# A change to a kernel

A Trainium2 kernel in Tile. Each change is traced through the code before it is run; then its result is given, and at the end why.

## The inputs

From the reference program:

~~~python
D_MODEL = 2048
BATCH = 1
SEQ = 512
DEPTH = 1
BRANCH_W = D_MODEL // 2
HEAD_DIM = 128
N_HEADS_A = BRANCH_W // HEAD_DIM
DH_A = HEAD_DIM // 2
DV_A = HEAD_DIM
N_HEADS_B = BRANCH_W // HEAD_DIM
N_KV_B = N_HEADS_B // 4
GROUP_B = N_HEADS_B // N_KV_B
DH_B = HEAD_DIM
ROPE_THETA = 10000.0
GRID_W = 64
Q_BLOCK = 128
EPS = 1e-6
COL_SIZES = (
    N_HEADS_A * 2 * DH_A,
    N_HEADS_A * 2 * DH_A,
    N_HEADS_A * DV_A,
    BRANCH_W,
    N_HEADS_B * DH_B,
    N_KV_B * DH_B,
    N_KV_B * DH_B,
    BRANCH_W,
    D_MODEL,
    D_MODEL,
)
COL_TOTAL = int(sum(COL_SIZES))
SPLIT_POINTS = tuple(int(c) for c in np.cumsum(COL_SIZES)[:-1])
kernel_name = "hybrid_gated_diffattn_axialgqa_block"
_drawn_inputs = setup_inputs
def setup_inputs(seed: int = 0) -> dict:
    key = jax.random.key(seed)
    ks = jax.random.split(key, 16)
    f32 = jnp.float32
    x = jax.random.normal(ks[0], (BATCH, SEQ, D_MODEL), f32)
    norm_g = 1.0 + 0.01 * jax.random.normal(ks[1], (DEPTH, D_MODEL), f32)
    w_in = jax.random.normal(ks[2], (DEPTH, D_MODEL, COL_TOTAL), f32) * D_MODEL ** -0.5
    lambda_q1 = 0.1 * jax.random.normal(ks[3], (DEPTH, DH_A), f32)
    lambda_k1 = 0.1 * jax.random.normal(ks[4], (DEPTH, DH_A), f32)
    lambda_q2 = 0.1 * jax.random.normal(ks[5], (DEPTH, DH_A), f32)
    lambda_k2 = 0.1 * jax.random.normal(ks[6], (DEPTH, DH_A), f32)
    subln_g = 1.0 + 0.01 * jax.random.normal(ks[7], (DEPTH, DV_A), f32)
    q_norm_g = 1.0 + 0.01 * jax.random.normal(ks[8], (DEPTH, DH_B), f32)
    k_norm_g = 1.0 + 0.01 * jax.random.normal(ks[9], (DEPTH, DH_B), f32)
    w_out_a = jax.random.normal(ks[10], (DEPTH, BRANCH_W, D_MODEL), f32) * BRANCH_W ** -0.5
    w_out_b = jax.random.normal(ks[11], (DEPTH, BRANCH_W, D_MODEL), f32) * BRANCH_W ** -0.5
    w_o = jax.random.normal(ks[12], (DEPTH, D_MODEL, D_MODEL), f32) * D_MODEL ** -0.5
    final_g = 1.0 + 0.01 * jax.random.normal(ks[13], (D_MODEL,), f32)
    return {"x": x, "norm_g": norm_g, "w_in": w_in,
            "lambda_q1": lambda_q1, "lambda_k1": lambda_k1,
            "lambda_q2": lambda_q2, "lambda_k2": lambda_k2,
            "subln_g": subln_g, "q_norm_g": q_norm_g, "k_norm_g": k_norm_g,
            "w_out_a": w_out_a, "w_out_b": w_out_b, "w_o": w_o, "final_g": final_g}
def setup_inputs(seed=0):
    import zlib
    import numpy as np
    out = dict(_drawn_inputs(seed))
    spreads = {}
    factors = {'norm_g': 8.0,
     'lambda_q1': 8.0,
     'lambda_k1': 5.961,
     'lambda_q2': 8.0,
     'lambda_k2': 2.728,
     'subln_g': 8.0,
     'q_norm_g': 8.0,
     'k_norm_g': 8.0,
     'final_g': 5.551}
    for name, (base, spread) in spreads.items():
        noise = np.random.default_rng([zlib.crc32(name.encode()), seed]).standard_normal(out[name].shape)
        drawn = base * np.exp(spread * noise) if base else spread * noise
        out[name] = __import__('jax').numpy.asarray(drawn.astype(out[name].dtype))
    for name, factor in factors.items():
        out[name] = (out[name] * factor).astype(out[name].dtype)
    return out
~~~

## The kernel

This version passes the check below. Parts that the changes do not touch are left out, as marked.

~~~python
import math
from contextlib import ExitStack
import numpy as np
import concourse.bass as bass
import concourse.tile as tile
from concourse import mybir
from concourse._compat import with_exitstack
from concourse.masks import make_identity
F32 = mybir.dt.float32
F32R = mybir.dt.float32r
AF = mybir.ActivationFunctionType
ALU = mybir.AluOpType
AX = mybir.AxisListType
P = 128
D = 2048
S = 512
NT = S // P
NK = D // P
BW = 1024
EPS = 1e-6
LAM_INIT = 0.2
GRID_W = 64
O_QA, O_KA, O_VA, O_ZA, O_QB, O_KB, O_VB, O_ZB, O_GA, O_GB = (
    0, 1024, 2048, 3072, 4096, 5120, 5376, 5632, 6656, 8704,
)
COLS = 10752
B_KA, B_QA, B_VA, B_KB, B_VB, B_QB, V_ALL = 0, 8, 16, 24, 26, 28, 36
COLUMN = {
    first + i: c0 + i * P
    for first, n, c0 in ((B_KA, 8, O_KA), (B_QA, 8, O_QA), (B_VA, 8, O_VA), (B_KB, 2, O_KB), (B_VB, 2, O_VB), (B_QB, 8, O_QB))
    for i in range(n)
}
STRASSEN_BLOCKS = [(16, 17, 18, 19), (20, 21, 22, 23), (24, 25, 26, 27), (28, 29, 30, 31)]
FILL_BLOCKS = [(32, 33), (2, 10), (3, 11), (34, 35), (4, 12), (5, 13), (6, 14), (7, 15)]
HEADS = "B0 B1 A0 B2 B3 B4 B5 A1 A2 B6 B7 A3 A4 A5 A6 A7".split()
WIDE = "0125"
FILL_FIRST = 6
FILLS = "141 141 131 131 030 021 032 142 121 350 121 131 332 331 222 232".split()
@with_exitstack
def hybrid_block_kernel(
    ctx: ExitStack,
    tc: tile.TileContext,
    x, norm_g, w_in, lq1, lk1, lq2, lk2, subln_g, q_norm_g, k_norm_g,
    w_out_a, w_out_b, w_o, final_g, cos_a, sin_a, cos_b, sin_b, out,
):
    nc = tc.nc
    const = ctx.enter_context(tc.tile_pool(name="const", bufs=1))
    dram = ctx.enter_context(tc.tile_pool(name="dram", bufs=1, space=bass.MemoryType.DRAM))
    ps_pool = ctx.enter_context(tc.tile_pool(name="ps", bufs=1, space=bass.MemoryType.PSUM))
    banks = {}
    def share_banks(**kw):
        banks.update(kw)
    def bank(kind, shape):
        ring = banks[kind]
        ring.append(ring.pop(0))
        return ps_pool.tile([P, *shape], F32, name=kind, tag=f"bank{ring[-1]}")
    def acc_tile(*shape):
        return bank("acc", shape)
    def aux(*shape):
        return bank("aux", shape or (S,))
    wraw = ctx.enter_context(tc.tile_pool(name="wraw", bufs=1))
    wp = ctx.enter_context(tc.tile_pool(name="wp", bufs=3))
    ident = const.tile([P, P], F32, name="ident")
    make_identity(nc, ident)
    neg_half = const.tile([P, 4], F32, name="neg_half")
    nc.vector.memset(neg_half, -0.5)
    eps_t = const.tile([P, 1], F32, name="eps_t")
    nc.vector.memset(eps_t, EPS)
    sub_g, nlam = (const.tile([P, 1], F32, name=n) for n in ("sub_g", "nlam"))
    lsum = const.tile([P, 2], F32, name="lsum")
    ones = const.tile([P, P], F32R, name="ones")
    ones_f = const.tile([P, P], F32, name="ones_f")
    nc.vector.memset(ones_f, 1.0 / P)
    nc.vector.tensor_copy(out=ones, in_=ones_f)
    def rsqrt_pool(dst, ss, mul, add, n):
        nc.gpsimd.tensor_scalar(out=dst, in0=ss, scalar1=mul, scalar2=add, op0=ALU.mult, op1=ALU.add)
        nc.gpsimd.tensor_tensor(out=dst, in0=dst, in1=neg_half[:, :n], op=ALU.pow)
    def hi_lo(hi, lo, src):
        nc.scalar.copy(out=hi, in_=src)
        nc.vector.tensor_tensor(out=lo, in0=src, in1=hi.bitcast(F32), op=ALU.subtract)
    slots = [f"w_raw{i}" for i in range(8)]
    turn = [0]
    def raw_tile(slot, shape, dtype=F32):
        return wraw.tile([P, *shape], dtype, name="w_raw", tag=slots[slot])
    def split_w(raw, free=None):
        shape = list(raw.shape)
        if free is None:
            hi = wp.tile(shape, F32R, name="w_hi", tag="w_hi")
            lo = wp.tile(shape, F32R, name="w_lo", tag="w_lo")
        else:
            hi, lo = (raw_tile(free + i, shape[1:], F32R) for i in range(2))
        hi_lo(hi, lo, raw)
        return hi, lo
    def load_w(w, pieces, kc, step):
        raw = raw_tile(turn[0] % 8, (step, sum(n for _, n in pieces)))
        turn[0] += 1
        at = 0
        for c0, n in pieces:
            nc.sync.dma_start(
                out=raw[:, :, at:at + n],
                in_=w[kc * P:(kc + step) * P, c0:c0 + n].rearrange("(k p) n -> p k n", p=P),
            )
            at += n
        return raw
    def stream_steps(w, pieces, nk, natural, act, done, order=None, early=None, halves=False):
        width = sum(n for _, n in pieces)
        step = 1024 // width
        order = order or list(range(0, nk, step))
        cols = width // P
        if natural:
            per = S // width
            units = [(t // per, slice(t % per * width, t % per * width + width), slice(None), (t,),
                      t % per == 0, t % per == per - 1) for t in range(NT)]
        elif halves:
            per = 1
            units = [(c, slice(h * 256, h * 256 + 256), slice(c * P, c * P + P), (h,), h == 0, h == 1)
                     for h in range(2) for c in range(cols)]
        else:
            per = 1
            units = [(c, slice(None), slice(c * P, c * P + P), (), True, True) for c in range(cols)]
        acc = [acc_tile(S) for _ in range(units[-1][0] + 1)]
        group = 2 if halves else 1
        for at in range(0, nk // step, group):
            kcs = order[at:at + group]
            ws = [split_w((early or {}).get(kc) or load_w(w, pieces, kc, step)) for kc in kcs]
            for u in range(2):
                part = units[u * len(units) // 2:(u + 1) * len(units) // 2]
                for kc, (hi, lo) in zip(kcs, ws):
                    for b, place, sl, what, first, last in part:
                        for k in range(step):
                            ah, al = act(kc + k, *what)
                            wh, wl = hi[:, k, sl], lo[:, k, sl]
                            ops = ((ah, wh), (ah, wl), (al, wh)) if natural else ((wh, ah), (wl, ah), (wh, al))
                            for i, (l, r) in enumerate(ops):
                                nc.tensor.matmul(out=acc[b][:, place], lhsT=l, rhs=r,
                                                 start=first and kc == order[0] and k == 0 and i == 0,
                                                 stop=last and kc == order[-1] and k == step - 1 and i == 2)
                        if kc == order[-1] and last:
                            done(b * per, acc[b])
                    yield
    def stream(*args, **kw):
        for _ in stream_steps(*args, **kw):
            pass
    def strassen(w, c_left, c_right, act, natural, tmp, done, tail=None, before={}):
        H = NK // 2
        def load(slot, half, c0):
            tiles = []
            for p in range(2):
                r = raw_tile(slot * 2 + p, (4, 256))
                row = (half * H + p * 4) * P
                nc.sync.dma_start(out=r, in_=w[row:row + 4 * P, c0:c0 + 256].rearrange("(k p) n -> p k n", p=P))
                tiles.append(r)
            return tiles
        def sub(dst, x0, x1):
            for d, u, v in zip(dst, x0, x1):
                nc.vector.tensor_tensor(out=d, in0=u, in1=v, op=ALU.subtract)
        def product(name, b, by_row=False, parts=None):
            if name in before:
                before[name]()
            ps = [acc_tile(256) for _ in range(2)] if by_row else acc_tile(2, 256)
            ah, al = act[name]
            parts = parts or {}
            steps = [(p, u) for p in range(2) for u in range(2)]
            if by_row:
                steps = [(p, u) for u in range(2) for p in range(2)]
            for n, (p, u) in enumerate(steps):
                if p not in parts:
                    parts[p] = split_w(b[p])
                hi, lo = parts[p]
                sl = slice(u * P, (u + 1) * P)
                for k in range(4):
                    kk = p * 4 + k
                    if natural:
                        ops = ((ah[:, kk, sl], hi[:, k, :]), (al[:, kk, sl], hi[:, k, :]),
                               (ah[:, kk, sl], lo[:, k, :]))
                    else:
                        ops = ((hi[:, k, sl], ah[:, kk, :]), (hi[:, k, sl], al[:, kk, :]),
                               (lo[:, k, sl], ah[:, kk, :]))
                    for i, (l, r) in enumerate(ops):
                        nc.tensor.matmul(out=ps[u] if by_row else ps[:, u, :], lhsT=l, rhs=r,
                                         start=n % (2 if by_row else 4) == 0 and k == 0 and i == 0,
                                         stop=n % 2 == 1 and (by_row or n == 3) and k == 3 and i == 2)
            return ps
        def plus(dst, ps, sb):
            nc.vector.tensor_tensor(out=dst, in0=ps, in1=sb, op=ALU.add)
            return dst
        b11 = load(0, 0, c_left)
        b21 = load(2, 1, c_left)
        b12 = load(1, 0, c_right)
        b22 = load(3, 1, c_right)
        p1 = product("a11", b11)
        u = tmp()
        nc.scalar.copy(out=u, in_=p1)
        p2 = product("a12", b21)
        sub(b11, b12, b11)
        p5 = product("s1", b11)
        done(0, 0, p2, u)
        sub(b11, b22, b11)
        p6 = product("s2", b11)
        plus(u, p6, u)
        t = plus(tmp(), p5, u)
        sub(b12, b22, b12)
        if tail:
            p4 = product("s4", b22)
            tail(u, p5, t)
            done(0, 1, p4, None)
        p3 = product("s3", b12)
        sub(b21, b21, b11)
        if tail:
            parts = {0: split_w(b21[0])}
            parts[1] = split_w(b21[1], 6)
            done(1, 1, p3, None)
            done(1, 0, product("a22", b21, True, parts), None)
        else:
            plus(u, p3, u)
            done(1, 1, p5, u)
            done(0, 1, product("s4", b22), t)
            done(1, 0, product("a22", b21), u)
        o = [slots[2 * i:2 * i + 2] for i in range(4)]
        slots[:] = o[1] + o[0] + o[3] + o[2]
    zg = dram.tile([2 * BW, S], F32, name="zg")
    gg = dram.tile([2 * D, S], F32, name="gg")
    og = dram.tile([2 * BW, S], F32, name="og")
    yg = dram.tile([D, S], F32, name="yg")
    pv = dram.tile([V_ALL, P, NT, P], F32, name="pv")
    def quarter(pool, name):
        return tuple(pool.tile([P, 8, 256], F32R, name=name + e, tag=name + e) for e in "hl")
    xa = ctx.enter_context(tc.tile_pool(name="xa", bufs=1))
    xw = [[xa.tile([P, 2, 8, 256], F32R, name=f"a{k + 1}{e}", tag=f"a{k + 1}{e}") for e in "hl"] for k in range(2)]
    xq = {f"a{t + 1}{k + 1}": tuple(v[:, t] for v in xw[k]) for t in range(2) for k in range(2)}
    def x_act(k, t):
        sl = slice(t % 2 * P, t % 2 * P + P)
        return tuple(v[:, k % 8, sl] for v in xq["a" + str(1 + t // 2) + str(1 + k // 8)])
    written = {}
    def keep_cols(blocks, t0, nt, v):
        for i, b in enumerate(blocks):
            written[b] = written.get(b, 0) + nt
            nc.sync.dma_start(out=pv[b, :, t0:t0 + nt, :], in_=v[:, :, i * P:(i + 1) * P])
    def column_pieces(blocks):
        pieces = []
        for b in blocks:
            if pieces and sum(pieces[-1]) == COLUMN[b]:
                pieces[-1] = (pieces[-1][0], pieces[-1][1] + P)
            else:
                pieces.append((COLUMN[b], P))
        return pieces
    def plain_cols(blocks, place, **kw):
        per = NT // len(blocks)
        def kept(t0, ps):
            o = place()
            nc.scalar.copy(out=o, in_=ps)
            keep_cols(blocks, t0, per, o.rearrange("p (t n) -> p t n", t=per))
        return stream_steps(w_in, column_pieces(blocks), NK, True, x_act, kept, **kw)
    def plain_rows(blocks, place, **kw):
        def kept(c, ps):
            o = place()
            nc.scalar.copy(out=o, in_=ps)
            written[blocks[c]] = NT
            nc.sync.dma_start(out=pv[blocks[c]].rearrange("p t n -> p (t n)"), in_=o)
        def act(k, half=None):
            return tuple(v[:, :, k % 8, :] if half is None else v[:, half, k % 8, :] for v in xw[k // 8])
        return stream_steps(w_in, column_pieces(blocks), NK, False, act, kept, **kw)
    share_banks(acc=[0, 1, 2, 3], aux=[4, 5, 6, 7])
    with tc.tile_pool(name="xs", bufs=1) as xs:
        for n in ("s1", "s2", "s3"):
            xq[n] = quarter(xs, n)
        sq = xs.tile([P, D], F32, name="sq", tag="s4h")
        with tc.tile_pool(name="xn", bufs=1) as xn:
            grow = xn.tile([NK, P], F32, name="grow")
            nc.sync.dma_start(out=grow, in_=norm_g.rearrange("o (c p) -> (o c) p", p=P))
            xt = xn.tile([P, NT, D], F32, name="xt")
            first = {}
            for t in range(NT):
                for i in range(2):
                    c = slice(i * (D // 2), (i + 1) * (D // 2))
                    nc.sync.dma_start(out=xt[:, t, c], in_=x[t * P:(t + 1) * P, c])
                if t == 1:
                    blocks = [B_KA, B_KA + 1, B_QA, B_QA + 1]
                    first = {kc: load_w(w_in, column_pieces(blocks), kc, 2) for kc in (0, 8)}
            gn = xn.tile([P, NK], F32, name="gn")
            ps = aux()
            nc.tensor.transpose(out=ps[:, :NK], in_=grow, identity=ident[:NK, :NK])
            nc.vector.tensor_copy(out=gn, in_=ps[:, :NK])
            for t in range(NT):
                ss = xn.tile([P, 2], F32, name="ss", tag="ss", bufs=4)
                for i in range(2):
                    c = slice(i * (D // 2), (i + 1) * (D // 2))
                    nc.scalar.activation(out=sq[:, c], in_=xt[:, t, c], func=AF.Square, accum_out=ss[:, i:i + 1])
                r = xn.tile([P, 1], F32, name="r", tag="r", bufs=4)
                nc.gpsimd.tensor_tensor(out=r, in0=ss[:, 0:1], in1=ss[:, 1:2], op=ALU.add)
                rsqrt_pool(r, r, 1.0 / D, EPS, 1)
                for c in (slice(0, 512), slice(512, 1024)):
                    v = xt[:, t].rearrange("p (k c) -> p k c", k=2)[:, :, c]
                    nc.vector.tensor_scalar(out=v, in0=v, scalar1=r, scalar2=None, op0=ALU.mult)
            xq["s4"] = quarter(xs, "s4")
            def turned_in(kp):
                v = xt.rearrange("p (t j) (k c) -> p t j k c", j=2, k=2)
                return v[:, :, :, :, kp * P:kp * P + 256]
            def x_quarters(kp):
                halves = [slice(0, 1), slice(1, 2)] if kp == 0 else [slice(0, 2)]
                tiles = [(kh, k) for kh in range(2) for k in range(kp, kp + 2)]
                ps = {i: aux(2, 256) for i in tiles}
                for th in halves:
                    for kh, k in tiles:
                        c = kh * 8 + k
                        for t in range(th.start * 2, th.stop * 2):
                            nc.tensor.transpose(out=ps[kh, k][:, t // 2, t % 2 * P:t % 2 * P + P],
                                                in_=xt[:, t, c * P:c * P + P], identity=ident)
                        hi, lo = (v[:, th, k, :] for v in xw[kh])
                        src, g = ps[kh, k][:, th, :], gn[:, c:c + 1]
                        nc.scalar.mul(out=hi, in_=src, mul=g)
                        nc.vector.scalar_tensor_tensor(out=lo, in0=src, scalar=g, in1=hi.bitcast(F32),
                                                       op0=ALU.mult, op1=ALU.subtract)
                for kh, k in tiles:
                    c = kh * 8 + k
                    nc.scalar.mul(out=turned_in(kp)[:, :, k - kp, kh, :], in_=ps[kh, k], mul=gn[:, c:c + 1])
            def x_sums(names):
                for kp in range(0, 8, 2):
                    a11, a12, a21, a22 = (turned_in(kp)[:, t, :, k, :] for t in range(2) for k in range(2))
                    for name in names:
                        dst, u, v, op = {"s1": (a22, a21, a22, ALU.add), "s2": (a22, a22, a11, ALU.subtract),
                                         "s4": (a12, a12, a22, ALU.subtract),
                                         "s3": (a21, a11, a21, ALU.subtract)}[name]
                        nc.vector.tensor_tensor(out=dst, in0=u, in1=v, op=op)
                        hi, lo = (q[:, kp:kp + 2, :] for q in xq[name])
                        hi_lo(hi, lo, dst)
                    yield
            def early():
                return xn.tile([P, 2, 256], F32, name="early", tag="early", bufs=2)
            start = plain_rows(blocks, lambda: early().rearrange("p a b -> p (a b)"), early=first, halves=True,
                               order=[k for kp in range(0, 8, 2) for k in (kp, 8 + kp)])
            sums = x_sums(("s1", "s2"))
            x_quarters(0)
            for kp in range(0, 8, 2):
                for n in range(3 if kp == 6 else 4):
                    next(start)
                    if n == 0 and kp < 6:
                        x_quarters(kp + 2)
                next(sums)
            for _ in start:
                pass
            def project(blocks, tmp, result, **kw):
                def kept(th, ch, ps, sb):
                    v = result(ps)
                    nc.vector.tensor_tensor(out=v, in0=ps, in1=sb, op=ALU.add)
                    if v is not ps:
                        keep_cols(blocks[ch * 2:ch * 2 + 2], th * 2, 2, v)
                strassen(w_in, COLUMN[blocks[0]], COLUMN[blocks[2]], xq, True, tmp, kept, **kw)
            results = []
            def in_xt(ps):
                results.append(ps)
                return ps if len(results) == 1 else xt[:, len(results) % 4, :S].rearrange("p (a b) -> p a b", a=2)
            def late_sums():
                for _ in x_sums(("s4", "s3")):
                    pass
                v = xt[:, 1, :S].rearrange("p (a b) -> p a b", a=2)
                nc.scalar.copy(out=v, in_=results[0])
                keep_cols(STRASSEN_BLOCKS[0][:2], 0, 2, v)
            project(STRASSEN_BLOCKS[0], early, in_xt, before={"s2": late_sums})
        with tc.tile_pool(name="sp", bufs=6) as sp:
            def tmp():
                return sp.tile([P, 2, 256], F32, name="kept", tag="kept")
            for blocks in STRASSEN_BLOCKS[1:]:
                project(blocks, tmp, lambda ps: tmp())
            nc.sync.dma_start(out=sub_g, in_=subln_g.rearrange("o p -> p o"))
            nc.vector.tensor_scalar(out=sub_g, in0=sub_g, scalar1=LAM_INIT - 1.0, scalar2=None, op0=ALU.mult)
            lam4, lprod = (sp.tile([P, n, 64], F32, name="lam", tag="kept") for n in (4, 2))
            for i, v in enumerate((lq1, lk1, lq2, lk2)):
                nc.sync.dma_start(out=lam4[:, i, :], in_=v.broadcast_to([P, 64]))
            for i in range(2):
                nc.vector.tensor_tensor(out=lprod[:, i, :], in0=lam4[:, 2 * i, :], in1=lam4[:, 2 * i + 1, :], op=ALU.mult)
            nc.vector.tensor_reduce(out=lsum, in_=lprod, axis=AX.X, op=ALU.add)
            nc.scalar.activation(out=lsum, in_=lsum, func=AF.Exp)
            nc.vector.tensor_tensor(out=nlam, in0=lsum[:, 1:2], in1=lsum[:, 0:1], op=ALU.subtract)
            nc.vector.tensor_scalar(out=nlam, in0=nlam, scalar1=-LAM_INIT, scalar2=None, op0=ALU.add)
            for c0, n, func, dst in ((O_ZA, BW, AF.Silu, zg[0:BW]), (O_ZB, BW, AF.Silu, zg[BW:]),
                                     (O_GA, D, AF.Sigmoid, gg[0:D]), (O_GB, D, AF.Sigmoid, gg[D:])):
                for g in range(0, n, S):
                    def gate(th, ch, ps, sb, g=g, func=func, dst=dst):
                        v = tmp()
                        nc.vector.tensor_tensor(out=v, in0=ps, in1=sb, op=ALU.add)
                        nc.scalar.activation(out=v, in_=v, func=func)
                        row = g + ch * 256
                        nc.sync.dma_start(
                            out=dst[row:row + 256, th * 256:th * 256 + 256].rearrange("(c p) t -> p c t", p=P),
                            in_=v)
                    strassen(w_in, c0 + g, c0 + g + 256, xq, False, tmp, gate)
    share_banks(acc=[4, 5], aux=[6, 7, 0, 1, 2, 3])
    ap = ctx.enter_context(ExitStack())
    at = ap.enter_context(tc.tile_pool(name="at", bufs=2))
    atc = ap.enter_context(tc.tile_pool(name="atc", bufs=1))
    tc.keep_in_program_order(nc.scalar.preload_act_table_set("natural_log_exp_and_others"))
    ca, sa = (atc.tile([P, S], F32, name=n) for n in ("ca", "sa"))
    for tl, src in ((ca, cos_a), (sa, sin_a)):
        nc.sync.dma_start(out=tl, in_=src)
    tabs = []
    def b_tables():
        for nm, src in (("q", q_norm_g), ("k", k_norm_g)):
            g = at.tile([P, P], F32, name="g_" + nm, tag="z", bufs=2)
            nc.sync.dma_start(out=g, in_=src.broadcast_to([P, P]))
            tcb = atc.tile([P, NT, P], F32, name=f"tc_{nm}")
            tsb = atc.tile([P, NT, P], F32, name=f"ts_{nm}")
            nc.sync.dma_start(out=tcb, in_=cos_b.rearrange("(t p) c -> p t c", p=P))
            nc.sync.dma_start(out=tsb, in_=sin_b.rearrange("(t p) c -> p t c", p=P))
            gv = g.rearrange("p (h r j) -> p h r j", h=2, r=2)
            engine = nc.vector if nm == "q" else nc.gpsimd
            for t in range(NT):
                engine.tensor_tensor(out=tcb[:, t, :], in0=tcb[:, t, :], in1=g, op=ALU.mult)
                ov = tsb[:, t, :].rearrange("p (h r j) -> p h r j", h=2, r=2)
                for r in range(2):
                    engine.tensor_tensor(out=ov[:, :, r, :], in0=ov[:, :, r, :],
                                         in1=gv[:, :, 1 - r, :], op=ALU.mult)
            tabs.append((tcb, tsb))
    def load_rows(src, row, tag, bufs):
        g = at.tile([P, S], F32, name="rows", tag=tag, bufs=bufs)
        nc.sync.dma_start(out=g, in_=src[row * P:(row + 1) * P, :])
        return g
    def load_block(b, n="cols"):
        assert written[b] == NT
        v = at.tile([P, NT, P], F32, name=n, tag="cols", bufs=6)
        nc.sync.dma_start(out=v, in_=pv[b])
        return v
    def load_roped(b):
        assert written[b] == NT
        src = pv[b].rearrange("p t n -> p (t n)")
        v = at.tile([P, S], F32, name="cols", tag="cols", bufs=6)
        o = at.tile([P, S], F32, name="other", tag="rope2", bufs=2)
        nc.sync.dma_start(out=v, in_=src)
        for i in range(0, P, 32):
            j = i ^ 32
            nc.sync.dma_start(out=o[i:i + 32], in_=src[j:j + 32])
        nc.vector.tensor_tensor(out=o, in0=o, in1=sa, op=ALU.mult)
        nc.vector.tensor_tensor(out=v, in0=v, in1=ca, op=ALU.mult)
        nc.vector.tensor_tensor(out=v, in0=v, in1=o, op=ALU.add)
        return v
    def scale_rows(v, r, light):
        if light:
            nc.scalar.mul(out=v, in_=v, mul=r)
        else:
            nc.vector.tensor_scalar(out=v, in0=v, scalar1=r, scalar2=None, op0=ALU.mult)
    def rope_b(v, tab, mul, add):
        sq = at.tile([P, P], F32, name="bsq", tag="bsq", bufs=1)
        ss = at.tile([P, NT], F32, name="ssb", tag="ssb", bufs=4)
        for t in range(NT):
            nc.scalar.activation(out=sq, in_=v[:, t, :], func=AF.Square, accum_out=ss[:, t:t + 1])
        rsqrt_pool(ss, ss, mul, add, NT)
        t2 = at.tile([P, NT, P], F32, name="rope2", tag="rope2", bufs=2)
        tcb, tsb = tab
# ... lines 449 to 452 left out
        nc.vector.tensor_tensor(out=v, in0=v, in1=tcb, op=ALU.mult)
        nc.vector.tensor_tensor(out=v, in0=v, in1=t2, op=ALU.add)
        return ss
    def softmax_exp(sps, e, ssum, scale=1.0):
        nmax = at.tile([P, 1], F32, name="nmax", tag="nmax", bufs=4)
        nc.vector.tensor_reduce(out=nmax, in_=sps, axis=AX.X, op=ALU.max, negate=True)
        if scale != 1.0:
            nc.vector.tensor_tensor(out=nmax, in0=nmax, in1=scale, op=ALU.mult)
        nc.scalar.activation(out=e, in_=sps, func=AF.Exp, bias=nmax, scale=scale, accum_out=ssum)
    def p_tile():
        return at.tile([P, S], F32, name="p", tag="p", bufs=4)
    def turned(v):
        tp = aux()
        for t in range(NT):
            nc.tensor.transpose(out=tp[:, t * P:(t + 1) * P], in_=v[:, t, :], identity=ident)
        return tp
    def split_block(b, pool, name):
        v = load_block(b, name)
        h, l = (pool.tile([P, NT, P], F32R, name=name + e, tag=name + e, bufs=1) for e in "hl")
        hi_lo(h, l, v)
        return h, l
    class Head:
        def double(self):
            pass
        def turn_p(self):
            self.pt = []
            for j in range(NT):
                tp = aux()
                for i in range(NT):
                    nc.tensor.transpose(out=tp[:, i * P:(i + 1) * P],
                                        in_=self.p[i][:, j * P:(j + 1) * P], identity=ident)
                ph = at.tile([P, S], F32R, name="ph", tag="ph", bufs=4)
                pl = at.tile([P, S], F32R, name="pl", tag="pl", bufs=4)
                hi_lo(ph, pl, tp)
                self.pt.append((ph, pl))
        def attend(self):
            o = aux()
            vh, vl = self.v
            for j, (ph, pl) in enumerate(self.pt):
                for i, (l, r) in enumerate(((vh[:, j], ph), (vl[:, j], ph), (vh[:, j], pl))):
                    nc.tensor.matmul(out=o, lhsT=l, rhs=r, start=j == 0 and i == 0,
                                     stop=j == NT - 1 and i == 2)
            return o
    class HeadA(Head):
        def __init__(self, hd):
            self.hd = hd
        def prepare(self):
            self.k, self.q = load_roped(B_KA + self.hd), load_roped(B_QA + self.hd)
        def double(self):
            self.kd = [at.tile([P, S], F32, name="kd", tag="kd", bufs=2) for _ in range(2)]
            for half in range(2):
                for d in range(2):
                    nc.sync.dma_start(out=self.kd[half][d * 64:d * 64 + 64], in_=self.k[half * 64:half * 64 + 64])
        def turn(self):
            q = self.q
            self.ops = []
            for half in range(2):
                src, oth = slice(half * 64, half * 64 + 64), slice(64 - half * 64, P - half * 64)
                kh = at.tile([P, S], F32R, name="kh", tag="kh")
                kl = at.tile([P, S], F32R, name="kl", tag="kl")
                hi_lo(kh, kl, self.kd[half])
                qs = at.tile([P, S], F32R, name="qs", tag="qs")
                nc.scalar.mul(out=qs[src], in_=q[src], mul=0.125)
                nc.vector.scalar_tensor_tensor(out=qs[oth], in0=q[src], scalar=0.125,
                                               in1=qs[src].bitcast(F32), op0=ALU.mult, op1=ALU.subtract)
                self.ops.append((qs, kh, kl))
            self.v = split_block(B_VA + self.hd, at, "va")
            self.z = load_rows(zg, self.hd, "z", 2)
            self.p = []
        def scores(self, i):
            sl = slice(i * P, (i + 1) * P)
            ssum = at.tile([P, 2], F32, name="ssum", tag="ssum")
            es = []
            for half in range(2):
# ... lines 527 to 530 left out
                e = p_tile() if half == 0 else at.tile([P, S], F32, name="e2", tag="e2")
                softmax_exp(sp, e, ssum[:, half:half + 1])
                es.append(e)
            rs = at.tile([P, 2], F32, name="rs", tag="rs")
# ... lines 535 to 540 left out
        def finish(self):
            ops = self.attend()
            self.o = at.tile([P, S], F32, name="o", tag="o", bufs=1)
            sq = at.tile([P, S], F32, name="osq", tag="y0", bufs=1)
            nc.scalar.activation(out=sq, in_=ops, func=AF.Square)
            nc.scalar.copy(out=self.o, in_=ops)
            self.sq = [at.tile([P, S], F32R, name="sq" + e, tag="sq" + e, bufs=1) for e in "hl"]
            hi_lo(*self.sq, sq)
        def norm(self):
# ... lines 550 to 552 left out
            y0 = at.tile([P, S], F32, name="y0", tag="y0", bufs=1)
            nc.scalar.activation(out=y0, in_=ms, func=AF.Ln, bias=eps_t)
            nc.scalar.activation(out=y0, in_=y0, func=AF.Exp, scale=-0.5)
            y1 = at.tile([P, S], F32, name="y1", tag="sqh", bufs=1)
# ... lines 557 to 563 left out
    class HeadB(Head):
        def __init__(self, hd):
            self.hd, self.light = hd, str(hd) in WIDE
        def prepare(self):
            self.q = load_block(B_QB + self.hd)
            if not tabs:
                b_tables()
            self.r = rope_b(self.q, tabs[0], 1.0, P * EPS)
            g = self.hd // 4
            if g not in kv:
                kv[g] = load_block(B_KB + g)
                r = rope_b(kv[g], tabs[1], 1.0 / P, EPS)
                for t in range(NT):
                    scale_rows(kv[g][:, t, :], r[:, t:t + 1], False)
        def turn(self):
            g = self.hd // 4
            if not isinstance(kv[g], tuple):
                k = tuple(atc.tile([P, S], F32R, name="kb" + e, tag="kb" + e) for e in "hl")
                hi_lo(*k, turned(kv[g]))
                kv[g] = k, split_block(B_VB + g, atc, "vb")
            self.k, self.v = kv[g]
            self.qt = at.tile([P, S], F32R, name="qh", tag="kh"), at.tile([P, S], F32R, name="ql", tag="kl")
            hi_lo(*self.qt, turned(self.q))
            self.z = load_rows(zg, 8 + self.hd, "z", 2)
            self.p = []
        def scores(self, i):
# ... lines 590 to 595 left out
            ssum = at.tile([P, 2], F32, name="ssum", tag="ssum")
            softmax_exp(sp, e, ssum[:, 0:1], self.r[:, i:i + 1])
            rs = at.tile([P, 2], F32, name="rs", tag="rs")
# ... lines 599 to 601 left out
        def finish(self):
            o = self.attend()
            nc.vector.tensor_tensor(out=self.z, in0=o, in1=self.z, op=ALU.mult)
            keep_og(8 + self.hd, self.z)
        def norm(self):
            pass
    ogq, kept_og, split_og = {}, set(), set()
    def og_tiles(half):
        ogq[half] = tuple(xa.tile([P, 8, S], F32R, name=f"og{half}{e}", tag=f"a{half + 1}{e}") for e in "hl")
    def og_act(k):
        return tuple(v[:, k % 8, :] for v in ogq[k // 8])
    def keep_og(k, v):
        if k // 8 in ogq:
            hi_lo(*og_act(k), v)
            split_og.add(k)
        else:
            nc.sync.dma_start(out=og[k * P:(k + 1) * P, :], in_=v)
            kept_og.add(k)
    def og_split(most=2 * BW):
        for k in sorted(kept_og - split_og):
            if most and k // 8 in ogq:
                hi_lo(*og_act(k), load_rows(og, k, "z", 2))
                split_og.add(k)
                most -= 1
    def fill_steps(blocks, **kw):
        def place():
            return at.tile([P, S], F32, name="kq", tag="kq")
        return (plain_rows if blocks[0] < B_VA else plain_cols)(blocks, place, **kw)
    def fillers():
        for blocks in FILL_BLOCKS[:-1]:
# ... lines 632 to 639 left out
            def yb_done(c, ps, n=n):
                j = c * 8 + n
                g = load_rows(gg, NK + j, "kq", 2)
                nc.vector.tensor_tensor(out=g, in0=ps, in1=g, op=ALU.mult)
                nc.sync.dma_start(out=yg[j * P:(j + 1) * P, :], in_=g)
# ... lines 645 to 653 left out
    def fill(n):
        for _ in range(n):
            next(filler, None)
# ... lines 657 to 691 left out
    share_banks(acc=list(banks["aux"] + banks["acc"]), aux=[])
    mp = ctx.enter_context(tc.tile_pool(name="mp", bufs=1))
    mq = {n: quarter(mp, n) for n in ("a11", "a12", "a22", "s1", "s2")}
    for n, e in (("s3", "h"), ("s4", "l")):
        m = xa.tile([P, 2, 8, 256], F32R, name="m" + n, tag="a2" + e)
        mq[n] = m[:, 0], m[:, 1]
    with tc.tile_pool(name="ya", bufs=1) as yp:
        def row(src, j, tag):
            g = yp.tile([P, S], F32, name="rows", tag=tag, bufs=2)
            nc.sync.dma_start(out=g, in_=src[j * P:(j + 1) * P, :])
            return g
        for n in range(4):
            mg = yp.tile([P, 4, S], F32, name="mg", tag="mg")
            def ya_done(c, ps, n=n, mg=mg):
                j = c // 2 * 8 + n * 2 + c % 2
                g = row(gg, j, "g")
                yb = row(yg, j, "yb")
                with tc.high_priority() if n == 3 else ExitStack():
                    nc.vector.tensor_tensor(out=g, in0=ps, in1=g, op=ALU.mult)
                    nc.vector.tensor_tensor(out=mg[:, c, :], in0=g, in1=yb, op=ALU.add)
# ... lines 712 to 715 left out
            s = yp.tile([P, 2, 256], F32, name="ms", tag="ms")
            s3 = yp.tile([P, 2, 256], F32, name="ms3", tag="ms3")
# ... lines 718 to 720 left out
            def put(name, b=b, m_sums=m_sums):
                src, first = m_sums[name]
                if first:
                    o, u, v, op = first
                    nc.vector.tensor_tensor(out=o, in0=u, in1=v, op=op)
                hi_lo(mq[name][0][:, b, :], mq[name][1][:, b, :], src)
# ... lines 727 to 729 left out
        xr = [xa.tile([P, 2, D], F32, name="xr" + e, tag="a1" + e) for e in "hl"]
        for t in range(NT):
            nc.sync.dma_start(out=xr[t // 2][:, t % 2, :], in_=x[t * P:(t + 1) * P, :])
        ssf = const.tile([P, NT, 8], F32, name="ssf")
        gained = []
        def residual(th, ch, ps, sb, n, junk=None):
            c = slice(n * S + ch * 256, n * S + ch * 256 + 256)
            v = xr[th][:, :, c]
            for r in (sb, ps):
                if r is not None:
                    nc.vector.tensor_tensor(out=v, in0=r, in1=v, op=ALU.add)
            i = n * 2 + (ch + th) % 2
            for u in range(2):
                nc.scalar.activation(out=ps[:, u, :] if junk is None else junk, in_=v[:, u, :], func=AF.Square,
                                     accum_out=ssf[:, th * 2 + u, i:i + 1])
            return th, c
        def o_first(th, ch, ps, sb):
            gained.append(residual(th, ch, ps, sb, 0))
        def y_tmp():
            y_turn.append(1)
            return yp.tile([P, 2, 256], F32, name="ytmp", tag=("g", "yb")[len(y_turn) % 2], bufs=2)
        y_turn = []
        strassen(w_o, 0, 256, mq, True, y_tmp, o_first, before={k: (lambda k=k: put(k)) for k in m_sums})
    fp = ctx.enter_context(tc.tile_pool(name="fp", bufs=1))
    gf = fp.tile([P, D], F32, name="gf")
    nc.sync.dma_start(out=gf, in_=final_g.broadcast_to([P, D]))
    def gain(th, c):
        for u in range(2):
            v = xr[th][:, u, c]
            nc.gpsimd.tensor_tensor(out=v, in0=v, in1=gf[:, c], op=ALU.mult)
    for v in gained:
        gain(*v)
    def o_tmp():
        return fp.tile([P, 2, 256], F32, name="otmp", tag="otmp", bufs=4)
    part = fp.tile([P, NT], F32, name="part")
    def finish_rows(th, ch, ps, sb):
        c = slice(3 * S + ch * 256, 3 * S + ch * 256 + 256)
        rows = [(th * 2 + u, xr[th][:, u, :], ps[u] if isinstance(ps, list) else ps[:, u, :]) for u in range(2)]
        def added(t, v, p):
            nc.vector.tensor_tensor(out=v[:, c], in0=p, in1=v[:, c], op=ALU.add)
        def squares(t, v, p):
            junk = fp.tile([P, 256], F32, name="junk", tag="junk", bufs=2)
            nc.scalar.activation(out=junk, in_=v[:, c], func=AF.Square, accum_out=ssf[:, t, 7:8])
        def factor(t):
            r = fp.tile([P, 1], F32, name="fr", tag="fr", bufs=2)
            nc.gpsimd.tensor_scalar(out=r, in0=ssf[:, t, 7:8], scalar1=1.0 / D, scalar2=part[:, t:t + 1],
                                    op0=ALU.mult, op1=ALU.add)
            nc.gpsimd.tensor_tensor(out=r, in0=r, in1=neg_half[:, :1], op=ALU.pow)
            return r
        def last_gain(v, r):
            nc.vector.scalar_tensor_tensor(out=v[:, c], in0=v[:, c], scalar=r, in1=gf[:, c],
                                           op0=ALU.mult, op1=ALU.mult)
        cut = 768
        def scaled(v, r):
            nc.scalar.mul(out=v[:, :cut], in_=v[:, :cut], mul=r)
            nc.vector.tensor_scalar(out=v[:, cut:c.start], in0=v[:, cut:c.start], scalar1=r, scalar2=None, op0=ALU.mult)
        def stored(t, v, r):
            if c.stop < D:
                nc.vector.tensor_scalar(out=v[:, c.stop:], in0=v[:, c.stop:], scalar1=r, scalar2=None, op0=ALU.mult)
            for a, b in ((0, cut), (cut, D)):
                nc.sync.dma_start(out=out[t * P:(t + 1) * P, a:b], in_=v[:, a:b])
        with tc.manual_schedule(engines={mybir.EngineType.DVE, mybir.EngineType.Activation}):
# ... lines 792 to 802 left out
            else:
# ... lines 804 to 815 left out
                stored(t1, v1, r1)
    def tail(u, p5, t):
        left, right = slice(3 * S, 3 * S + 256), slice(3 * S + 256, D)
        for th, c, r in ((1, right, p5), (0, right, t), (1, right, u), (1, left, u)):
            w = xr[th][:, :, c]
            nc.vector.tensor_tensor(out=w, in0=r, in1=w, op=ALU.add)
    for n in range(1, 4):
        def o_done(th, ch, ps, sb, n=n):
# ... lines 824 to 826 left out
            junk = fp.tile([P, 256], F32, name="junk", tag="junk", bufs=2) if n == 3 else None
# ... lines 828 to 837 left out
def _tables():
    f = np.float32
    def angles(pos, dim):
        inv = (f(1.0) / (f(10000.0) ** (np.arange(0, dim, 2, dtype=f) / f(dim)))).astype(f)
        return pos.astype(f)[:, None] * inv[None, :]
    def pair(a):
        c, s = np.cos(a).astype(f), np.sin(a).astype(f)
        return np.concatenate([c, c], 1), np.concatenate([-s, s], 1)
# ... lines 846 to 849 left out
    return {"cos_a": np.tile(ca.T, (2, 1)), "sin_a": np.tile(sa.T, (2, 1)), "cos_b": np.concatenate([cr, cc], 1),
            "sin_b": np.concatenate([sr, sc], 1)}
_SHAPES = {
# ... lines 853 to 856 left out
def kernel(**inputs):
# ... lines 858 to 863 left out
    for name, a in {**given, **_tables()}.items():
        a = np.ascontiguousarray(a)
        arrays[f"in_{name}_dram"] = a
        args.append(nc.dram_tensor(f"in_{name}_dram", a.shape, mybir.dt.from_np(a.dtype), kind="ExternalInput").ap())
    o = nc.dram_tensor("out_dram", (S, D), F32, kind="ExternalOutput").ap()
# ... lines 869 to 873 left out
~~~

## The check

Each version is built for the chip and then run in the instruction-level simulator with its race detector on. The run must end, and the outputs must be finite and agree with the reference within bounds. A version can fail by a data race, a semaphore race, a deadlock, NaN or inf, wrong values, a read of memory that it has not written, or a refusal by the build. The simulator fills memory that was never written with NaN and refuses most reads of bytes that still belong to an earlier tile. Tile gives a tile its slot at its first write; tiles of one tag take their slots in the order in which the code first writes them, while other ready work may be reordered; a deadlock over slots is found when the kernel is built.

## Change 1, to the kernel above

~~~diff
--- before.py
+++ after.py
@@ -30,7 +30,8 @@
     for first, n, c0 in ((B_KA, 8, O_KA), (B_QA, 8, O_QA), (B_VA, 8, O_VA), (B_KB, 2, O_KB), (B_VB, 2, O_VB), (B_QB, 8, O_QB))
     for i in range(n)
 }
-STRASSEN_BLOCKS = [(16, 17, 18, 19), (20, 21, 22, 23), (24, 25, 26, 27), (28, 29, 30, 31)]
+STRASSEN_BLOCKS = [(16, 17, 18, 19), (28, 29, 30, 31)]
+WIDE_BLOCKS = [tuple(range(20, 28))]
 FILL_BLOCKS = [(32, 33), (2, 10), (3, 11), (34, 35), (4, 12), (5, 13), (6, 14), (7, 15)]
 HEADS = "B0 B1 A0 B2 B3 B4 B5 A1 A2 B6 B7 A3 A4 A5 A6 A7".split()
 WIDE = "0125"
@@ -46,14 +47,19 @@
     nc = tc.nc
     const = ctx.enter_context(tc.tile_pool(name="const", bufs=1))
     dram = ctx.enter_context(tc.tile_pool(name="dram", bufs=1, space=bass.MemoryType.DRAM))
-    ps_pool = ctx.enter_context(tc.tile_pool(name="ps", bufs=1, space=bass.MemoryType.PSUM))
+    ps_pools = ctx.enter_context(ExitStack())
     banks = {}
+    def new_banks(unit):
+        ps_pools.close()
+        banks["pool"] = unit, ps_pools.enter_context(
+            tc.tile_pool(name="ps_" + unit, bufs=1, space=bass.MemoryType.PSUM))
     def share_banks(**kw):
         banks.update(kw)
     def bank(kind, shape):
         ring = banks[kind]
         ring.append(ring.pop(0))
-        return ps_pool.tile([P, *shape], F32, name=kind, tag=f"bank{ring[-1]}")
+        unit, pool = banks["pool"]
+        return pool.tile([P, *shape], F32, name=kind, tag=f"{unit}{ring[-1]}")
     def acc_tile(*shape):
         return bank("acc", shape)
     def aux(*shape):
@@ -85,8 +91,7 @@
     def split_w(raw, free=None):
         shape = list(raw.shape)
         if free is None:
-            hi = wp.tile(shape, F32R, name="w_hi", tag="w_hi")
-            lo = wp.tile(shape, F32R, name="w_lo", tag="w_lo")
+            hi, lo = (wp.tile(shape, F32R, name=n, tag=n) for n in ("w_hi", "w_lo"))
         else:
             hi, lo = (raw_tile(free + i, shape[1:], F32R) for i in range(2))
         hi_lo(hi, lo, raw)
@@ -218,6 +223,75 @@
             done(1, 0, product("a22", b21), u)
         o = [slots[2 * i:2 * i + 2] for i in range(4)]
         slots[:] = o[1] + o[0] + o[3] + o[2]
+    def strassen_wide(w, left, right, act, wide, done, late=False):
+        H = NK // 2
+        def load(q, half, pieces):
+            tiles = []
+            for p in range(4):
+                if q < 2:
+                    r = raw_tile(q * 4 + p, (2, S))
+                else:
+                    r = wide.tile([P, 2, S], F32, name="w_raw", tag=f"w_wide{p}")
+                row, at = (half * H + p * 2) * P, 0
+                for c0, n in pieces:
+                    nc.sync.dma_start(out=r[:, :, at:at + n],
+                                      in_=w[row:row + 2 * P, c0:c0 + n].rearrange("(k p) n -> p k n", p=P))
+                    at += n
+                tiles.append(r)
+            return tiles
+        def sub(dst, x0, x1):
+            for d, u, v in zip(dst, x0, x1):
+                nc.vector.tensor_tensor(out=d, in0=u, in1=v, op=ALU.subtract)
+        def product(name, b):
+            ps = acc_tile(2, S)
+            ah, al = act[name]
+            for p in range(4):
+                hi, lo = split_w(b[p])
+                for u in range(2):
+                    sl = slice(u * P, (u + 1) * P)
+                    for k in range(2):
+                        kk = p * 2 + k
+                        for i, (l, r) in enumerate(((ah, hi), (al, hi), (ah, lo))):
+                            nc.tensor.matmul(out=ps[:, u, :], lhsT=l[:, kk, sl], rhs=r[:, k, :],
+                                             start=kk == 0 and i == 0, stop=kk == H - 1 and i == 2)
+            return ps
+        def tmp(tag):
+            return wide.tile([P, 2, S], F32, name="wide_" + tag, tag="wide_" + tag)
+        def plus(dst, ps, sb):
+            nc.vector.tensor_tensor(out=dst, in0=ps, in1=sb, op=ALU.add)
+            return dst
+        b11, b12 = load(0, 0, left), None
+        if late:
+            b12 = load(1, 0, right)
+        b21 = load(2, 1, left)
+        b12 = b12 or load(1, 0, right)
+        p1 = product("a11", b11)
+        u = tmp("u")
+        nc.scalar.copy(out=u, in_=p1)
+        if not late:
+            p2 = product("a12", b21)
+            b22 = load(2, 1, right)
+        sub(b11, b12, b11)
+        p5 = product("s1", b11)
+        if late:
+            p2 = product("a12", b21)
+            b22 = load(2, 1, right)
+        done(0, 0, plus(tmp("c"), p2, u))
+        sub(b11, b22, b11)
+        p6 = product("s2", b11)
+        plus(u, p6, u)
+        t = plus(tmp("t"), p5, u)
+        sub(b12, b22, b12)
+        p3 = product("s3", b12)
+        b21 = load(1, 1, left)
+        plus(u, p3, u)
+        done(1, 1, plus(tmp("c"), p5, u))
+        if late:
+            ring = banks["acc"]
+            ring[0], ring[1] = ring[1], ring[0]
+        done(0, 1, plus(t, product("s4", b22), t))
+        sub(b21, b21, b11)
+        done(1, 0, plus(u, product("a22", b21), u))
     zg = dram.tile([2 * BW, S], F32, name="zg")
     gg = dram.tile([2 * D, S], F32, name="gg")
     og = dram.tile([2 * BW, S], F32, name="og")
@@ -260,6 +334,7 @@
         def act(k, half=None):
             return tuple(v[:, :, k % 8, :] if half is None else v[:, half, k % 8, :] for v in xw[k // 8])
         return stream_steps(w_in, column_pieces(blocks), NK, False, act, kept, **kw)
+    new_banks("bank")
     share_banks(acc=[0, 1, 2, 3], aux=[4, 5, 6, 7])
     with tc.tile_pool(name="xs", bufs=1) as xs:
         for n in ("s1", "s2", "s3"):
@@ -357,7 +432,19 @@
                 nc.scalar.copy(out=v, in_=results[0])
                 keep_cols(STRASSEN_BLOCKS[0][:2], 0, 2, v)
             project(STRASSEN_BLOCKS[0], early, in_xt, before={"s2": late_sums})
+        slots[:] = slots[2:4] + slots[0:2] + slots[4:]
+        new_banks("pair")
+        share_banks(acc=[2, 3, 0, 1])
+        with tc.tile_pool(name="wide", bufs=1) as wide:
+            for n, blocks in enumerate(WIDE_BLOCKS):
+                def kept(th, ch, v, blocks=blocks):
+                    keep_cols(blocks[ch * 4:ch * 4 + 4], th * 2, 2, v)
+                strassen_wide(w_in, column_pieces(blocks[:4]), column_pieces(blocks[4:]), xq, wide, kept, late=n == 0)
+        slots[:] = slots[0:2] + slots[4:6] + slots[2:4] + slots[6:8]
         with tc.tile_pool(name="sp", bufs=6) as sp:
+            new_banks("bank")
+            free = [2 * i + j for i in banks["acc"] for j in range(2)]
+            share_banks(acc=free[:4])
             def tmp():
                 return sp.tile([P, 2, 256], F32, name="kept", tag="kept")
             for blocks in STRASSEN_BLOCKS[1:]:
~~~

### Trace

1. Hunks in order.
 - `STRASSEN_BLOCKS` shrinks to two tuples; `WIDE_BLOCKS = [tuple(range(20, 28))]` is new.
 - `ps_pool` becomes a replaceable pool from `new_banks(unit)`; PSUM tags are now `f"{unit}{ring[-1]}"`.
 - `split_w` builds `w_hi` and `w_lo` in a generator.
 - `strassen_wide` is new: tags `w_wide0..3`, `wide_u`, `wide_c`, `wide_t`, wraw slots 0–7, PSUM tiles [128, 2, 512].
 - `new_banks("bank")` is called before the first `share_banks`.
 - After the first `project`: `slots` permuted, `new_banks("pair")`, ring `[2, 3, 0, 1]`, pool `wide`, one call with `late=True`, `slots` permuted again.
 - Inside `sp`: `new_banks("bank")`, and `acc` set from `free[:4]`.

2. Are all blocks still produced? The old list covered 16–31. Now 16–19 come from `STRASSEN_BLOCKS[0]`, 20–27 from the wide call and 28–31 from `STRASSEN_BLOCKS[1:]`. `FILL_BLOCKS` is unchanged. For the wide call, `keep_cols(blocks[ch * 4:ch * 4 + 4], th * 2, 2, v)` adds 2 for th=0 and 2 for th=1, so `written[b] == NT` holds. Complete.

3. Are the columns right? `COLUMN[20]` is 2048+4·128=2560, and 20–23 merge into `[(2560, 512)]`. Blocks 24, 25 are 5120 and 5248; 26, 27 are 5376 and 5504. They merge into `[(5120, 512)]`. Each piece fills `r[:, :, 0:512]` entirely, so no unwritten tail remains in a raw tile.

4. Rows: `row = (half * H + p * 2) * P` with H=8. For p=0, half=0 the rows are 0–255; p=3 gives 768–1023; half=1, p=3 gives 1792–2047. In `product`, `kk = p * 2 + k` runs 0..7 and matches the eight 128-row pieces of each act quarter, shape [128, 8, 256]. `sl` is 0–127 or 128–255. Operands are F32R on both sides; K=128, M=128, N=512. One output is 512 fp32, which fills exactly one bank, the limit the Trainium skill's PSUM page gives per matmul.

5. Do the two accumulation groups interfere? They are open together: for each p, u=0 and then u=1. `ps[:, u, :]` places u=1 at byte 2048, so it is another bank. `start=kk == 0 and i == 0` fires once per u, and the PSUM page limits the clearing to the bank containing the output. Twenty-four matmuls per bank follow, and `stop` falls at kk=7, i=2. No bits of the other group are cleared.

6. The algebra, with T1=B12−B11 and T2=B22−T1. `p1`=a11·B11; `u`=p1. `sub(b11, b12, b11)` gives T1 after p1's split; p5=s1·T1. p2=a12·B21, and C11=p2+u is taken while u is still p1. `sub(b11, b22, b11)` gives T2; p6=s2·T2; u=p1+p6; t=p5+u. `sub(b12, b22, b12)` gives B22−B12; p3=s3 times that; u gains p3; C22=p5+u. C12=s4·B22+t. Last, b21=B21−T2 and C21=u+a22·b21. Each term matches the non-tail branch of the old `strassen`.

7. Is B21 still B21 at the last product? The `w_wide` tiles that held it are replaced by `b22 = load(2, 1, right)`. It is loaded again by `b21 = load(1, 1, left)`: half=1, left columns, into slots 4–7. Those held b12, whose last reader is the split in `product("s3", b12)`, emitted before. b22 stays in `w_wide` until s4. T2 stays in slots 0–3 until the final `sub`. No live tile is overwritten.

8. `late` path: `b12 = None`, then `load(1, 0, right)`, then b21, then `b12 = b12 or ...` keeps the non-empty list. b22 is loaded after p2 and before its first reader, `sub(b11, b22, b11)`. All four acts exist: s1 and s2 from the first sums, s4 and s3 from `late_sums`, which runs in the earlier `project`; `xs` is still open.

9. PSUM ring by hand from `[2,3,0,1]`: p1→2, p5→3, p2→0, p6→1, p3→2. p1 was copied out to `u`, so pair2 is released by then. The ring is now [3,0,1,2]; the swap makes [0,3,1,2]. s4→0, whose p2 was read by C11; a22→3, whose p5 was last read by C22, emitted earlier. Every reuse follows its last reader in code, so slots cannot wait in a circle. Ring ends [1,2,0,3].

10. Does the return to single banks fit? `free` is [2,3,4,5,0,1,6,7], so acc=[2,3,4,5]. `aux` still lists 4–7, but both kinds take tags of one pool, and `aux` is not called before the next `share_banks`. A four-long ring serves `strassen` as before: p5's tag returns only at a22.

11. Changing pools: `ps_pools.close()` runs before the next pool opens, so eight banks are never needed twice. Four pairs of 4 KiB are 16 KiB per partition, exactly PSUM. Are old PSUM tiles still to be read? `start` is exhausted, and `results[0]` is read in `late_sums`, inside `project`. Every accessor precedes the close, and Tile makes a new tile wait for the releases that depend on all accessors. The close occurs inside `xs`, but that pool is SBUF, another space. `ExitStack` can be entered again after `close()`, and the first `aux` call comes after `new_banks("bank")`; `make_identity` takes no PSUM.

12. SBUF: `wide` holds 4·4+3·4=28 KiB with bufs=1. It opens after `xn` closes, and `xn` held 32 KiB of `xt` plus 4 KiB of `early`. There is no new peak. Raw tiles (2, 512) and `w_hi`/`w_lo` are 4 KiB, the old size.

13. Tag waits in `wide`: `wide_c` is written for C11, then for C22; the second waits only for C11's four stores, emitted before. `wide_u` and `wide_t` are written once and updated in place. b22 waits for the splits of b21 in `product("a12", ...)`, already in code. No wait points forward. The store and load queue share SP, but completion is handled by the semaphores Tile generates for each dependency.

14. Engine legality: `plus` has one PSUM input and one SBUF input, fp32, all from partition 0. `nc.scalar.copy(out=u, in_=p1)` reads two complete banks, 1024 elements. The two `slots` permutations each keep all eight names: 2:4, 0:2, 4: and 0:2, 4:6, 2:4, 6:8. Nothing is lost or doubled.

15. Left-out parts (scores, norm, fillers and others) might name `ps_pool`; printed lines take PSUM only through `bank`. No verdict is drawn from them.

16. No fault was followed to a failure. The riskiest new access is the second use of `w_wide` and slots 4–7 while the seven products run; `b21 = load(1, 1, left)`, placed after `product("s3", b12)`, closes it. For PSUM, the emission of every reader before `ps_pools.close()` closes the bank reuse. The forecast is a pass, with residual doubt on how the builder treats a PSUM pool replaced midway.

Verdict before the run: it passes the check (chance of passing: 88 in 100).

### Result

The version passed the check. It also gave the right result on a Trainium2 chip.

## Why change 1 passed

A near version was refused by the build:

~~~text
ValueError: only gpsimd can initiate dmas that cast (dtypes that differ, or float32r to float32r), but attempted to cast in_=AP(tensor=Tile(name='a1h_91', shape=VecI64([128, 2, 8, 256]), dtype=dt.float32r, base_partition=0, manual_sbuf_range=None, manual_base_name=None, donated_from=None), offset=2048, ap=[[4096, 128], [256, 8], [1, 256]], const_val=None, runtime_checks=(), dep_tracking_offset=None) to out=AP(tensor=Tile(name='a21_kept_87', shape=VecI64([2, 128, 8, 256]), dtype=dt.float32r, base_partition=0, manual_sbuf_range=None, manual_base_name=None, donated_from=None), offset=0, ap=[[2048, 128], [256, 8], [1, 256]], const_val=None, runtime_checks=(), dep_tracking_offset=None)
[cut]
~~~

From that version to this one (the hunks that bear on the fault; 5 others are left out):

~~~diff
--- before.py
+++ after.py
@@ -226,10 +224,13 @@
         o = [slots[2 * i:2 * i + 2] for i in range(4)]
         slots[:] = o[1] + o[0] + o[3] + o[2]
-    def strassen_wide(w, left, right, act, tmp, done):
+    def strassen_wide(w, left, right, act, wide, done, late=False):
         H = NK // 2
         def load(q, half, pieces):
             tiles = []
             for p in range(4):
-                r = wide.tile([P, 2, S], F32, name="w_raw", tag=wide_slots[q * 4 + p])
+                if q < 2:
+                    r = raw_tile(q * 4 + p, (2, S))
+                else:
+                    r = wide.tile([P, 2, S], F32, name="w_raw", tag=f"w_wide{p}")
                 row, at = (half * H + p * 2) * P, 0
                 for c0, n in pieces:
@@ -251,34 +252,45 @@
                     for k in range(2):
                         kk = p * 2 + k
-                        ops = (ah[:, kk, sl], hi[:, k, :]), (al[:, kk, sl], hi[:, k, :]), (ah[:, kk, sl], lo[:, k, :])
-                        for i, (l, r) in enumerate(ops):
-                            nc.tensor.matmul(out=ps[:, u, :], lhsT=l, rhs=r, start=kk == 0 and i == 0,
-                                             stop=kk == H - 1 and i == 2)
+                        for i, (l, r) in enumerate(((ah, hi), (al, hi), (ah, lo))):
+                            nc.tensor.matmul(out=ps[:, u, :], lhsT=l[:, kk, sl], rhs=r[:, k, :],
+                                             start=kk == 0 and i == 0, stop=kk == H - 1 and i == 2)
             return ps
+        def tmp(tag):
+            return wide.tile([P, 2, S], F32, name="wide_" + tag, tag="wide_" + tag)
         def plus(dst, ps, sb):
             nc.vector.tensor_tensor(out=dst, in0=ps, in1=sb, op=ALU.add)
             return dst
-        b11, b21 = load(0, 0, left), load(2, 1, left)
-        b12, b22 = load(1, 0, right), load(3, 1, right)
+        b11, b12 = load(0, 0, left), None
+        if late:
+            b12 = load(1, 0, right)
+        b21 = load(2, 1, left)
+        b12 = b12 or load(1, 0, right)
         p1 = product("a11", b11)
-        u = tmp()
+        u = tmp("u")
         nc.scalar.copy(out=u, in_=p1)
-        p2 = product("a12", b21)
+        if not late:
+            p2 = product("a12", b21)
+            b22 = load(2, 1, right)
         sub(b11, b12, b11)
         p5 = product("s1", b11)
-        done(0, 0, p2, u)
+        if late:
+            p2 = product("a12", b21)
+            b22 = load(2, 1, right)
+        done(0, 0, plus(tmp("c"), p2, u))
         sub(b11, b22, b11)
         p6 = product("s2", b11)
         plus(u, p6, u)
-        t = plus(tmp(), p5, u)
+        t = plus(tmp("t"), p5, u)
         sub(b12, b22, b12)
         p3 = product("s3", b12)
+        b21 = load(1, 1, left)
+        plus(u, p3, u)
+        done(1, 1, plus(tmp("c"), p5, u))
+        if late:
+            ring = banks["acc"]
+            ring[0], ring[1] = ring[1], ring[0]
+        done(0, 1, plus(t, product("s4", b22), t))
         sub(b21, b21, b11)
-        done(1, 1, p3, t)
-        plus(u, p3, u)
-        done(0, 1, product("s4", b22), t)
-        done(1, 0, product("a22", b21), u)
-        o = [wide_slots[4 * i:4 * i + 4] for i in range(4)]
-        wide_slots[:] = o[1] + o[0] + o[3] + o[2]
+        done(1, 0, plus(u, product("a22", b21), u))
     zg = dram.tile([2 * BW, S], F32, name="zg")
     gg = dram.tile([2 * D, S], F32, name="gg")
@@ -286,5 +298,4 @@
     yg = dram.tile([D, S], F32, name="yg")
     pv = dram.tile([V_ALL, P, NT, P], F32, name="pv")
-    a21_kept = dram.tile([2, P, 8, 256], F32R, name="a21_kept")
     def quarter(pool, name):
         return tuple(pool.tile([P, 8, 256], F32R, name=name + e, tag=name + e) for e in "hl")
@@ -426,19 +433,17 @@
                 keep_cols(STRASSEN_BLOCKS[0][:2], 0, 2, v)
             project(STRASSEN_BLOCKS[0], early, in_xt, before={"s2": late_sums})
+        slots[:] = slots[2:4] + slots[0:2] + slots[4:]
         new_banks("pair")
-        share_banks(acc=[2, 3, 0, 1], aux=[])
-        for i, v in enumerate(xw[0]):
-            nc.sync.dma_start(out=a21_kept[i], in_=v[:, 1])
-        places = [v[:, 1, i * 4:i * 4 + 4, :].bitcast(F32).rearrange("p a (b c) -> p (a b c)", b=1)
-                  .rearrange("p (a c) -> p a c", a=2) for v in xw[0] for i in range(2)]
-        def wide_tmp():
-            places.append(places.pop(0))
-            return places[-1]
+        share_banks(acc=[2, 3, 0, 1])
         with tc.tile_pool(name="wide", bufs=1) as wide:
-            for blocks in WIDE_BLOCKS:
-                project(blocks, wide_tmp, lambda ps: wide_tmp())
-        for i, v in enumerate(xw[0]):
-            nc.sync.dma_start(out=v[:, 1], in_=a21_kept[i])
+            for n, blocks in enumerate(WIDE_BLOCKS):
+                def kept(th, ch, v, blocks=blocks):
+                    keep_cols(blocks[ch * 4:ch * 4 + 4], th * 2, 2, v)
+                strassen_wide(w_in, column_pieces(blocks[:4]), column_pieces(blocks[4:]), xq, wide, kept, late=n == 0)
+        slots[:] = slots[0:2] + slots[4:6] + slots[2:4] + slots[6:8]
         with tc.tile_pool(name="sp", bufs=6) as sp:
+            new_banks("bank")
+            free = [2 * i + j for i in banks["acc"] for j in range(2)]
+            share_banks(acc=free[:4])
             def tmp():
                 return sp.tile([P, 2, 256], F32, name="kept", tag="kept")
~~~

The refused near version kept its wide temporaries inside `xw[0]`, whose tiles are float32r. It therefore had to park the a21 quarter in DRAM with `nc.sync.dma_start(out=a21_kept[i], in_=v[:, 1])`, `a21_kept` being F32R. The message names that pair: `a1h_91` to `a21_kept_87`, both float32r, on a queue that is not gpsimd.

The rule stands in the message and in the Trainium skill's DMA page: a float32r source is read as float32, so a float32r destination always casts, and casting belongs to GpSimd.

Here the temporaries come from `wide.tile([P, 2, S], F32, name="wide_" + tag, tag="wide_" + tag)`. The pool has 4·4 + 3·4 = 28 KiB, opened after `xn` (`xt` and `early` alone 36 KiB) has closed. `xq` is left untouched, no quarter of it has to be parked in DRAM, and every added DMA moves F32 to F32: weights into `raw_tile` or `w_wide`, results into `pv`. Inside `strassen_wide`, F32R is written by `hi_lo` alone, in compute instructions.

The reuse inside `strassen_wide` holds too: `b21 = load(1, 1, left)` comes after `product("s3", b12)`, and the ring swap gives s4 pair 0 and a22 pair 3, both read out earlier in the code.

The trace in hindsight. Steps 7, 9 and 11 decided it: raw slots, PSUM pairs and pool replacement each follow their last reader. Recounted: the ring ends [1,2,0,3], `free[:4]` is [2,3,4,5], four pairs of 4 KiB fill 16 KiB, and `wide` takes 28 KiB.

One check is missing: step 14 tests compute operands but no step compares the two dtypes of the added DMAs, the very rule that refused the near version. Step 12 placed the temporaries in `wide` without noting that they are F32.

The pass settles step 16's doubt about "how the builder treats a PSUM pool replaced midway", and step 15's about left-out lines naming `ps_pool`. The correct chip result agrees.

To carry over. When a change borrows or parks float32r tiles, check both dtypes and the issuing queue of each DMA: a float32r destination counts as a cast and is refused outside gpsimd, even from float32r.
